# A change to a kernel

A Trainium2 kernel in Tile for eight cores. Each change is traced through the code before it is run; then its result is given, and at the end why.

## The inputs

From the reference program:

~~~python
D_MODEL = 2048
BATCH = 1
SEQ = 256
DEPTH = 1
N_META = 16
D_MIX = D_MODEL
D_SC = D_MIX // 2
D_CF = D_MIX - D_SC
SC_WIDTH = 3
CF_WIDTH = 31
D_IN = 3 * D_SC + 2 * D_CF
D_FF = 5632
FFN_RES_SCALE = 0.5
EPS = 1e-6
kernel_name = "hymba_parallel_shortconv_conformer_macaron"
_drawn_inputs = setup_float32
def setup_float32(seed: int = 0) -> dict:
    key = jax.random.key(0)
    ks = jax.random.split(key, 24)
    f32 = jnp.float32
    nrm = lambda k, shape, scale: (jax.random.normal(k, shape, f32) * scale).astype(f32)
    gain = lambda k, shape: 1.0 + 0.05 * jax.random.normal(k, shape, f32)
    L = DEPTH
    return {
        "x": jax.random.normal(ks[0], (BATCH, SEQ, D_MODEL), f32),
        "meta_tokens": nrm(ks[1], (N_META, D_MODEL), 1.0),
        "ffn1_norm": gain(ks[2], (L, D_MODEL)),
        "ffn1_w_gate": nrm(ks[3], (L, D_MODEL, D_FF), D_MODEL ** -0.5),
        "ffn1_w_up": nrm(ks[4], (L, D_MODEL, D_FF), D_MODEL ** -0.5),
        "ffn1_w_down": nrm(ks[5], (L, D_FF, D_MODEL), D_FF ** -0.5),
        "mix_norm": gain(ks[6], (L, D_MODEL)),
        "w_in": nrm(ks[7], (L, D_MODEL, D_IN), D_MODEL ** -0.5),
        "b_in": nrm(ks[8], (L, D_IN), 0.02),
        "conv_sc_w": nrm(ks[9], (L, SC_WIDTH, D_SC), SC_WIDTH ** -0.5),
        "conv_cf_w": nrm(ks[10], (L, CF_WIDTH, D_CF), CF_WIDTH ** -0.5),
        "conv_cf_b": nrm(ks[11], (L, D_CF), 0.02),
        "ln_cf_g": gain(ks[12], (L, D_CF)),
        "ln_cf_b": nrm(ks[13], (L, D_CF), 0.02),
        "w_out": nrm(ks[14], (L, D_MIX, D_MODEL), D_MIX ** -0.5),
        "ffn2_norm": gain(ks[15], (L, D_MODEL)),
        "ffn2_w_gate": nrm(ks[16], (L, D_MODEL, D_FF), D_MODEL ** -0.5),
        "ffn2_w_up": nrm(ks[17], (L, D_MODEL, D_FF), D_MODEL ** -0.5),
        "ffn2_w_down": nrm(ks[18], (L, D_FF, D_MODEL), D_FF ** -0.5),
        "final_norm": gain(ks[19], (D_MODEL,)),
    }
def setup_float32(seed=0):
    import zlib
    import numpy as np
    out = dict(_drawn_inputs(seed))
    spreads = {}
    factors = {'b_in': 2.828, 'conv_cf_b': 4.561, 'ln_cf_g': 2.959, 'ln_cf_b': 8.0, 'ffn2_norm': 3.503}
    for name, (base, spread) in spreads.items():
        noise = np.random.default_rng([zlib.crc32(name.encode()), seed]).standard_normal(out[name].shape)
        drawn = base * np.exp(spread * noise) if base else spread * noise
        out[name] = __import__('jax').numpy.asarray(drawn.astype(out[name].dtype))
    for name, factor in factors.items():
        out[name] = (out[name] * factor).astype(out[name].dtype)
    return out
def setup_inputs():
    return {k: jnp.asarray(v).astype(jnp.bfloat16) for k, v in setup_float32(0).items()}
~~~

## The kernel

This version passes the check below.

~~~python
from concourse import mybir
import concourse.bass as bass
import concourse.masks as masks
C = ("core_a", "core_b", "hbm")
G = [list(range(8))]
EPS = 1e-6
def input_shard_spec():
    col = (None, None, C)
    return {
        "x": col, "meta_tokens": (None, C), "ffn1_norm": (None, C),
        "ffn1_w_gate": col, "ffn1_w_up": col, "ffn1_w_down": col,
        "ffn2_w_gate": col, "ffn2_w_up": col, "ffn2_w_down": col,
        "w_out": col, "conv_sc_w": col, "conv_cf_w": col,
        "conv_cf_b": (None, C), "ln_cf_g": (None, C), "ln_cf_b": (None, C),
        "mix_norm": (None, C), "ffn2_norm": (None, C), "final_norm": (C,),
    }
def kernel(tc, ins, outs):
    nc = tc.nc
    bf = mybir.dt.bfloat16
    f32 = mybir.dt.float32
    AF = mybir.ActivationFunctionType
    OP = mybir.AluOpType
    ET = mybir.EngineType
    out = outs[0][:].flatten_outer_dims()
    T, TO, NM = 272, 256, 16
    V, A, P, PE, SP = nc.vector, nc.scalar, nc.gpsimd, nc.tensor, nc.sync
    ins = {k: v[:] for k, v in ins.items()}
    x = ins["x"][0]
    meta = ins["meta_tokens"]
    pid_s = nc.sync.partition_id()
    with (
        tc.sbuf_pool(name="sb", bufs=1) as sb,
        tc.sbuf_pool(name="tmp", bufs=2) as tmp,
        tc.psum_pool(name="pacc", bufs=5) as pacc,
        tc.psum_pool(name="ptp", bufs=1) as ptp,
        tc.psum_pool(name="pfin", bufs=2) as pfin,
    ):
        def st(shape, dt, name, tag=None):
            return sb.tile(shape, dt, name=name, tag=tag or name)
        def acc():
            return pacc.tile([128, 512], f32, name="acc")
        def tp(shape=(128, 512), dt=f32):
            return ptp.tile(list(shape), dt, name="tp")
        hA1 = [st([128, 8, T], bf, f"hA1_{j}") for j in range(6)]
        hA2 = [t[:, :, 0:TO] for t in hA1]
        xg1 = [st([128, 8, T], bf, f"xg1_{i}") for i in range(2)]
        xg2 = [t[:, :, 0:TO] for t in xg1]
        fin = [st([128, 8, 130], f32, f"fin_{i}") for i in range(2)]
        yA = [t[:, :, 0:TO // 2].bitcast(bf) for t in fin]
        stA = [st([128, 8, 4], f32, f"st_{i}") for i in range(4)]
        shared = [t[:] for t in hA1 + xg1 + fin + stA]
        with (
            tc.collective(replica_groups=G, shared_outs=shared, sems=27) as cc,
            tc.manual_schedule(engines={ET.PE, ET.SP, ET.DVE, ET.Activation, ET.Pool}),
        ):
            sems = list(cc.sems)
            def gather(dst, src, pattern="R p f -> S p R f"):
                s = sems.pop(0)
                inc = cc.remote_dma_broadcast_einops(dst, src, remote_sem=s, repeat=pattern)
                cc.wait_inc(s, inc, acquire=[dst])
            hist = []
            def dep(d, on):
                tc.add_manual_dep(
                    d.ins, on.ins.name,
                    mybir.DependencyInfo(mybir.DependencyClass.Sync, mybir.DependencyReason.DATA),
                    reason="pace")
            def wl(o, i, us=1.0, after=None):
                d = nc.sync.dma_start(out=o, in_=i)
                if after is not None:
                    dep(d, after)
                ahead = 0.0
                for prev, c in reversed(hist):
                    if ahead >= 2.4:
                        dep(d, prev)
                        break
                    ahead += c
                hist.append((d, us))
            xn = st([128, 2, 256], bf, "xn")
            xm = st([16, 256], bf, "xm")
            vA = st([2, 128], bf, "vA")
            vB = st([45, 128], bf, "vB")
            row = lambda n: ins[n].rearrange("o (k p) -> (o k) p", p=128)
            nc.sync.dma_start(out=xn[:], in_=x.rearrange("(t p) d -> p t d", p=128))
            nc.scalar.dma_start(out=vA[:], in_=row("ffn1_norm"))
            nc.scalar.dma_start(out=xm[:], in_=meta)
            def gu_load(pref, tagA):
                g = ins[pref + "_w_gate"][0].rearrange("(k p) f -> p k f", p=128)
                u = ins[pref + "_w_up"][0].rearrange("(k p) f -> p k f", p=128)
                gA = st([128, 16, 320], bf, pref + "gA", tagA + "g")
                uA = st([128, 16, 320], bf, pref + "uA", tagA + "u")
                gB = st([128, 16, 384], bf, pref + "gB", "gB") if pref == "ffn1" else None
                uB = st([128, 16, 384], bf, pref + "uB", "uB") if pref == "ffn1" else None
                return g, u, gA, uA, gB, uB
            W1 = gu_load("ffn1", "A1")
            def ldA(W, a, b, after=None):
                g, u, gA, uA, _, _ = W
                wl(gA[:, a:b], g[:, a:b, 0:320], 0.98, after)
                wl(uA[:, a:b], u[:, a:b, 0:320], 0.98, after)
            def ldB(W, a, b, after=None):
                g, u, _, _, gB, uB = W
                wl(gB[:, a:b], g[:, a:b, 320:704], 1.2, after)
                wl(uB[:, a:b], u[:, a:b, 320:704], 1.2, after)
            wl(W1[2][:, 0:2], W1[0][:, 0:2, 0:320], 0.5)
            wl(W1[2][:, 2:4], W1[0][:, 2:4, 0:320], 0.5)
            wl(W1[3][:, 0:4], W1[1][:, 0:4, 0:320], 0.98)
            mh = st([128, 4], f32, "mh")
            V.memset(mh[:], -0.5)
            jk = tmp.tile([128, 256], bf, name="jk")
            A.activation(jk[:, 0:4], mh[:], AF.Silu)
            A.dma_start(out=vB[0:2, :], in_=row("mix_norm"))
            A.dma_start(out=vB[2:4, :], in_=row("ffn2_norm"))
            A.dma_start(out=vB[9:40, :], in_=ins["conv_cf_w"][0])
            A.dma_start(out=vB[40:43, :], in_=ins["conv_sc_w"][0])
            A.dma_start(out=vB[43:44, :], in_=ins["ln_cf_g"])
            A.dma_start(out=vB[44:45, :], in_=ins["ln_cf_b"])
            bv = ins["b_in"].rearrange("o (g c) -> (o g) c", g=5)
            nc.sync.dma_start(out=vB[4:9, :], in_=bv[:, bass.ds(pid_s * 128, 128)])
            def down_load(pref):
                wd = ins[pref + "_w_down"][0].rearrange("(R f) c -> R f c", R=8)
                d = [st([128, 4, 256], bf, f"{pref}d0", "d0")]
                d += [st([128, 8, 256], bf, f"{pref}d{j + 1}", f"d{j + 1}") for j in range(5)]
                hv = wd[:, 0:64].rearrange("(k e) f c -> e f k c", e=2)
                wl(d[0][0:64], hv[0], 0.4)
                wl(d[0][64:128], hv[1], 0.4)
                for j in range(5):
                    v = wd[:, 64 + 128 * j:192 + 128 * j].rearrange("R p c -> p R c")
                    wl(d[j + 1][:, 0:4], v[:, 0:4], 0.8)
                    wl(d[j + 1][:, 4:8], v[:, 4:8], 0.8)
                return d
            idb = st([128, 128], bf, "idb")
            masks.make_identity(nc, idb[:])
            idf = st([128, 128], f32, "idf")
            masks.make_identity(nc, idf[:])
            onesf = st([128, 128], f32, "onesf")
            V.memset(onesf[:], 1.0)
            onesc = st([128, 1], bf, "onesc")
            V.memset(onesc[:], 1.0)
            onesb = st([1, 128], bf, "onesb")
            V.memset(onesb[:], 1.0)
            own = [st([128, 3], f32, f"own_{i}") for i in range(3)]
            for o in own:
                V.memset(o[:], 0.0)
            zp = st([128, 32 + T], bf, "zp")
            V.memset(zp[:, 0:32], 0.0)
            def powr(o):
                P.tensor_tensor(o, o, mh[:, 0:o.shape[1]], op=OP.pow)
            wz = st([128, T], bf, "wz")
            V.memset(wz[:], 0.0)
            wu = acc()
            def busy(n):
                for _ in range(n):
                    PE.matmul(wu[:, 0:T], wz[:, 0:128], wz[:], start=True, stop=True)
            busy(8)
            t = tp((128, 2), bf)
            PE.transpose(t[:], vA[:], idb[0:2, 0:2])
            g1c = st([128, 2], f32, "g1c")
            V.tensor_copy(g1c[:], t[:])
            xres = st([128, 2, T], f32, "xres")
            tt = []
            for i in range(2):
                t = pfin.tile([128, T], bf, name="pf")
                for h in range(2):
                    PE.transpose(t[:, 16 + 128 * h:144 + 128 * h], xn[:, h, i * 128:(i + 1) * 128], idb[:])
                PE.transpose(t[:, 0:16], xm[:, i * 128:(i + 1) * 128], idb[0:16, 0:16])
                xs = tmp.tile([128, T], bf, name="xs")
                last = V.tensor_scalar(xs[:], t[:], g1c[:, i:i + 1], None, op0=OP.mult)
                gather(xg1[i][:], xs[:])
                tt.append(t)
            busy(18)
            for h in range(2):
                A.activation(jk[:], xn[:, h, :], AF.Square, scale=2048 ** -0.5, accum_out=own[0][:, h:h + 1])
            A.activation(jk[0:16], xm[:], AF.Square, scale=2048 ** -0.5, accum_out=own[0][0:16, 2:3])
            V.tensor_scalar(own[0][:], own[0][:], EPS / 8, None, op0=OP.add)
            gather(stA[0][:, :, 0:3], own[0][:])
            wm1 = st([128, 16, 128], bf, "wmix1")
            wm2 = st([128, 16, 128], bf, "wmix2")
            def mixcopy(W, wm, a, b):
                V.tensor_copy(wm[:, a:b, 0:64], W[2][:, a:b, 0:64])
                V.tensor_copy(wm[:, a:b, 64:128], W[3][:, a:b, 0:64])
            vc = st([128, 45], f32, "vc")
            xresg = st([128, 2, T], f32, "xresg")
            hg = st([128, 2], f32, "hg")
            hb = st([128, 1], f32, "hb")
            id2 = st([128, 128], f32, "id2")
            dgc = st([128, 34, 128], bf, "dgc")
            def small_vectors():
                for i in range(2):
                    V.tensor_copy(xres[:, i, :], tt[i][:])
                t = tp((128, 45), bf)
                PE.transpose(t[:], vB[:], idb[0:45, 0:45])
                V.tensor_copy(vc[:], t[:])
                for i in range(2):
                    V.tensor_scalar(xresg[:, i, :], xres[:, i, :], vc[:, i:i + 1], None, op0=OP.mult)
                V.tensor_scalar(hg[:], vc[:, 0:2], 0.5, None, op0=OP.mult)
                V.tensor_scalar(hb[:], vc[:, 8:9], 0.5, None, op0=OP.mult)
                V.tensor_scalar(id2[:], idf[:], 2.0, None, op0=OP.mult)
                for k in range(16, 34):
                    A.activation(dgc[:, k, :], idb[:], AF.Copy, scale=vc[:, 9 + k:10 + k])
            wl(W1[2][:, 4:8], W1[0][:, 4:8, 0:320], 0.98)
            wl(W1[3][:, 4:8], W1[1][:, 4:8, 0:320], 0.98, last)
            for q in range(2, 4):
                ldA(W1, 4 * q, 4 * q + 4)
            for q in range(4):
                ldB(W1, 4 * q, 4 * q + 4)
            D1 = down_load("ffn1")
            Wi = st([128, 5, 2, 8, 128], bf, "Wi")
            wiv = ins["w_in"][0].rearrange("(r i p) (g c) -> p g i r c", i=2, p=128, g=5)
            def ldWi(order, after=None):
                for g, i in order:
                    wl(Wi[:, g, i], wiv[:, g, i, :, bass.ds(pid_s * 128, 128)], 1.46, after)
            ldWi(((3, 0), (4, 0), (3, 1)))
            bcf = st([1, 128], bf, "bcf")
            nc.sync.dma_start(out=bcf[:], in_=ins["conv_cf_b"])
            Wo = st([128, 16, 256], bf, "Wo")
            wov = ins["w_out"][0].rearrange("(k p) c -> p k c", p=128)
            W2 = gu_load("ffn2", "A2")
            CH = ((128, 0), (128, 128), (16, 256))
            CH2 = CH[:2]
            def stat_mm(t, src, chunks, m):
                for c in (0, 2, 1) if len(chunks) == 3 else (0, 1):
                    n, c0 = chunks[c]
                    PE.matmul(t[0:n, c:c + 1], src[:, m, c0:c0 + n], onesc[:], start=m == 0 and c == 0,
                              stop=m == 1 and c == 1)
            def stat_send(t, chunks, o, dst):
                si = V.tensor_scalar(o[:, 0:2], t[:, 0:2], EPS / 8, None, op0=OP.add)
                if len(chunks) > 2:
                    si = V.tensor_scalar(o[0:16, 2:3], t[0:16, 2:3], EPS / 8, None, op0=OP.add)
                nch = len(chunks)
                gather(dst[:, :, 0:nch], o[:, 0:nch])
                return si
            def stat_sum(src, chunks, name):
                nch = len(chunks)
                rr = tmp.tile([128, 4], f32, name="rr")
                V.reduce_sum(rr[:, 0:nch], src[:, :, 0:nch].rearrange("p r c -> p c r"), axis=mybir.AxisListType.X)
                powr(rr[:, 0:nch])
                t = tp()
                n_all = sum(n for n, _ in chunks)
                for c, (n, c0) in enumerate(chunks):
                    dg = st([128, 128], f32, f"{name}dg{c}", f"dg{c}")
                    V.tensor_scalar(dg[0:n, 0:n], idf[0:n, 0:n], rr[0:n, c:c + 1], None, op0=OP.mult)
                    PE.matmul(t[:, c0:c0 + n], onesf[0:n, :], dg[0:n, 0:n], start=True, stop=True)
                rb = st([128, n_all], f32, name, "rb")
                V.tensor_copy(rb[:], t[:, 0:n_all])
                return rb
            def silu(o, v):
                A.activation(o, v, AF.Silu)
            def half_out(a, rb, n, hA):
                tg = tmp.tile([128, T], f32, name="tg")
                V.tensor_tensor(tg[0:64, 0:n], a[0:64, 0:n], rb[0:64, 0:n], op=OP.mult)
                tu = tmp.tile([128, T], bf, name="tu")
                V.tensor_tensor(tu[0:64, 0:n], a[64:128, 0:n], rb[64:128, 0:n], op=OP.mult)
                sg = tmp.tile([128, T], bf, name="sg")
                silu(sg[0:64, 0:n], tg[0:64, 0:n])
                hh = tmp.tile([128, T], bf, name="hh")
                V.tensor_tensor(hh[0:64, 0:n], sg[0:64, 0:n], tu[0:64, 0:n], op=OP.mult)
                gather(hA[0][0:64], hh[0:64, 0:n])
            def half_move(hA):
                V.tensor_copy(hA[0][64:128, 0:8:2, :], hA[0][0:64, 1:8:2, :])
            def pair_out(ag, au, rb, n, dst):
                tg = tmp.tile([128, T], f32, name="tg")
                V.tensor_tensor(tg[:, 0:n], ag[:, 0:n], rb[:, 0:n], op=OP.mult)
                tu = tmp.tile([128, T], bf, name="tu")
                V.tensor_tensor(tu[:, 0:n], au[:, 0:n], rb[:, 0:n], op=OP.mult)
                sg = tmp.tile([128, T], bf, name="sg")
                silu(sg[:, 0:n], tg[:, 0:n])
                hh = tmp.tile([128, T], bf, name="hh")
                V.tensor_tensor(hh[:, 0:n], sg[:, 0:n], tu[:, 0:n], op=OP.mult)
                gather(dst[:], hh[:, 0:n])
            def lhsA(W, wm, m, k):
                if m == 0:
                    return wm[:, k, :]
                j, s = divmod(m - 1, 2)
                return W[2 + s][:, k, 64 + 128 * j:192 + 128 * j]
            korder = list(range(0, 16, 2)) + list(range(1, 16, 2))
            def gate_up(W, wm, xg, n, hA, mid, rbf, first):
                accG = [acc() for _ in range(5)]
                def mmG(m, ks):
                    for k in ks:
                        PE.matmul(accG[m][:, 0:n], lhsA(W, wm, m, k), xg[k % 2][:, k // 2, :],
                                  start=k == 0, stop=k == 15)
                if first:
                    plan = ((0, 2), (1, 3), range(4, 8), range(8, 12), range(12, 16))
                    copies = {0: (0, 4), 2: (4, 8), 3: (8, 16)}
                else:
                    plan = ((0, 2), (4, 6), (1, 3), (5, 7), range(8, 12), range(12, 16))
                    copies = {0: (0, 4), 1: (4, 8), 4: (8, 16)}
                for q, ks in enumerate(plan):
                    if q in copies:
                        k0, k1 = copies[q]
                        for k in range(k0, k1, 4):
                            mixcopy(W, wm, k, k + 4)
                    for m in (1, 3, 2, 4, 0) if first and q < len(plan) - 1 else range(5):
                        mmG(m, ks)
                    mid(q)
                    if q == (3 if first else 4):
                        rb = rbf()
                half_out(accG[0], rb, n, hA)
                for j in range(2):
                    pair_out(accG[1 + 2 * j], accG[2 + 2 * j], rb, n, hA[1 + j])
                if first:
                    for k in range(16):
                        V.tensor_scalar(dgc[:, k, :], idb[:], vc[:, 9 + k:10 + k], None, op0=OP.mult)
                groups = ((0, 1), (2,))
                for js in groups:
                    ab = {j: (acc(), acc()) for j in js}
                    step = 4 if len(js) > 1 else 16
                    for k0 in range(0, 16, step):
                        for j in js:
                            for s in range(2):
                                for k in range(k0, k0 + step):
                                    PE.matmul(ab[j][s][:, 0:n], W[4 + s][:, k, 128 * j:128 * j + 128],
                                              xg[k % 2][:, k // 2, :], start=k == 0, stop=k == 15)
                    if js[0] == 2:
                        half_move(hA)
                    for j in js:
                        pair_out(*ab[j], rb, n, hA[3 + j])
            gate_up(W1, wm1, xg1, T, hA1, lambda q: small_vectors() if q == 1 else None,
                    lambda: stat_sum(stA[0], ((128, 16), (128, 144), (16, 0)), "rb1"), True)
            kt = ([(1, r) for r in range(8)] + [(0, q) for q in range(4)] + [(j, r) for j in range(2, 6) for r in range(8)])
            def hop(hA, j, r):
                return hA[0][:, 2 * r, :] if j == 0 else hA[j][:, r, :]
            accD = [acc(), acc()]
            def mmD(m, q):
                j, r = kt[q]
                PE.matmul(accD[m][:, 0:T], D1[j][:, r, 128 * m:128 * m + 128], hop(hA1, j, r),
                          start=q == 0, stop=q == 43)
            for q in range(12):
                mmD(0, q)
                mmD(1, q)
            x1 = st([128, 2, T], f32, "x1")
            x1g = st([128, 2, T], f32, "x1g")
            sq = st([128, 2, T], bf, "sq")
            tst = tp()
            for m in range(2):
                for q in range(12, 44):
                    mmD(m, q)
                    if m == 1 and q == 30:
                        stat_mm(tst, sq, CH, 0)
                xs = tmp.tile([128, T], bf, name="xs")
                xsi = V.scalar_tensor_tensor(xs[:], accD[m][:, 0:T], hg[:, m:m + 1], xresg[:, m, :],
                                       op0=OP.mult, op1=OP.add)
                gather(xg1[m][:], xs[:])
                if m == 0:
                    ldWi(((4, 1),), xsi)
                V.scalar_tensor_tensor(x1[:, m, :], accD[m][:, 0:T], 0.5, xres[:, m, :],
                                       op0=OP.mult, op1=OP.add)
                A.activation(sq[:, m, :], x1[:, m, :], AF.Square, scale=2048 ** -0.5)
                V.tensor_scalar(x1g[:, m, :], x1[:, m, :], vc[:, 2 + m:3 + m], None, op0=OP.mult)
            accW = dict((m, acc()) for m in (3, 4, 1, 2, 0))
            def mmW(m, i, rs=range(8)):
                c0 = (16, 14, 14, 0, 0)[m]
                for r in rs:
                    PE.matmul(accW[m][:, c0:T], Wi[:, m, i, r, :], xg1[i][:, r, c0:T],
                              start=i == 0 and r == 0, stop=i == 1 and r == 7)
            mmW(3, 0)
            stat_mm(tst, sq, CH, 1)
            si = stat_send(tst, CH, own[1], stA[1])
            ldWi(((1, 0), (2, 0), (1, 1), (2, 1), (0, 0), (0, 1)), si)
            wl(Wo[:, 0:4], wov[:, 0:4], 0.8)
            wl(Wo[:, 4:8], wov[:, 4:8], 0.8)
            wl(Wo[:, 8:12], wov[:, 8:12], 0.8)
            mmW(4, 0)
            mmW(4, 1)
            rr = tmp.tile([128, 4], f32, name="rr")
            V.reduce_sum(rr[:, 0:3], stA[1][:, :, 0:3].rearrange("p r c -> p c r"), axis=mybir.AxisListType.X)
            powr(rr[:, 0:3])
            trb = tp()
            rb2 = st([128, T], f32, "rb2", "rb")
            for c in (2, 0, 1):
                n, c0 = CH[c]
                dg = st([128, 128], f32, f"rb2dg{c}", f"dg{c}")
                V.tensor_scalar(dg[0:n, 0:n], idf[0:n, 0:n], rr[0:n, c:c + 1], None, op0=OP.mult)
                PE.matmul(trb[:, c0:c0 + n], onesf[0:n, :], dg[0:n, 0:n], start=True, stop=True)
            mmW(3, 1)
            gv = st([128, T], f32, "gv")
            av = st([128, T], f32, "av", "xresg")
            for z0, z1 in ((0, 144), (144, T)):
                V.tensor_copy(rb2[:, z0:z1], trb[:, z0:z1])
                V.tensor_tensor(gv[:, z0:z1], accW[4][:, z0:z1], rb2[:, z0:z1], op=OP.mult)
                A.activation(gv[:, z0:z1], gv[:, z0:z1], AF.Tanh, bias=hb[:], scale=0.5)
                V.tensor_tensor(av[:, z0:z1], accW[3][:, z0:z1], rb2[:, z0:z1], op=OP.mult)
                V.tensor_scalar(gv[:, z0:z1], gv[:, z0:z1], 0.5, 0.5, op0=OP.mult, op1=OP.add)
                V.scalar_tensor_tensor(zp[:, 32 + z0:32 + z1], av[:, z0:z1], vc[:, 7:8], gv[:, z0:z1],
                                       op0=OP.add, op1=OP.mult)
            mmW(1, 0)
            lnp = st([128, 4], f32, "lnp")
            pzs = [acc(), acc()]
            for c in range(2):
                pz = pzs[c]
                for k in range(31):
                    PE.matmul(pz[:, 0:128], zp[:, 18 + k + 128 * c:146 + k + 128 * c], dgc[:, k, :],
                              start=k == 0, stop=False)
                PE.matmul(pz[:, 0:128], onesb[:], bcf[:], start=False, stop=True)
                A.activation(jk[:, 0:128], pz[:, 0:128], AF.Square, scale=1.0 / 32, accum_out=lnp[:, 2 + c:3 + c])
                lni = A.activation(jk[:, 128:256], pz[:, 0:128], AF.Copy, scale=1.0 / 1024, accum_out=lnp[:, c:c + 1])
            gather(stA[2][:], lnp[:])
            wl(Wo[:, 12:16], wov[:, 12:16], 0.8, lni)
            ldA(W2, 0, 4, lni)
            mmW(1, 1)
            mmW(2, 0)
            mmW(2, 1)
            ls = st([128, 4], f32, "ls")
            V.reduce_sum(ls[:], stA[2][:].rearrange("p r c -> p c r"), axis=mybir.AxisListType.X)
            vr = st([128, 2], f32, "vr")
            V.tensor_tensor(vr[:], ls[:, 0:2], ls[:, 0:2], op=OP.mult)
            V.tensor_tensor(vr[:], ls[:, 2:4], vr[:], op=OP.subtract)
            V.tensor_scalar(vr[:], vr[:], 0.0, EPS, op0=OP.max, op1=OP.add)
            powr(vr[:])
            cv = st([128, T], f32, "cv")
            V.tensor_tensor(cv[:, 14:T], accW[1][:, 14:T], rb2[:, 14:T], op=OP.mult)
            zn = st([128, 2, 128], bf, "zn")
            t = tp((128, TO), bf)
            yc = st([128, TO], bf, "yc")
            nb = st([128, 1], f32, "nb")
            V.tensor_scalar(nb[:], ls[:, 1:2], vr[:, 1:2], -1.0, op0=OP.mult, op1=OP.mult)
            V.tensor_scalar(zn[:, 0, :], pzs[0][:, 0:128], ls[:, 0:1], vr[:, 0:1], op0=OP.subtract, op1=OP.mult)
            A.activation(zn[:, 1, :], pzs[1][:, 0:128], AF.Identity, scale=vr[:, 1:2], bias=nb[:])
            mmW(0, 0)
            for c in range(2):
                PE.transpose(t[:, 128 * c:128 * c + 128], zn[:, c, :], idb[:])
            yci = A.activation(yc[:], t[:], AF.Silu, scale=vc[:, 43:44], bias=vc[:, 44:45])
            gather(yA[1], yc[:])
            vv = st([128, T], f32, "vv")
            V.tensor_tensor(vv[:, 14:T], accW[2][:, 14:T], rb2[:, 14:T], op=OP.mult)
            V.tensor_scalar(vv[:, 14:T], vv[:, 14:T], vc[:, 6:7], None, op0=OP.add)
            cvv = st([128, T], bf, "cvv")
            V.scalar_tensor_tensor(cvv[:, 14:T], cv[:, 14:T], vc[:, 5:6], vv[:, 14:T], op0=OP.add, op1=OP.mult)
            mmW(0, 1)
            ps = acc()
            for k in range(3):
                PE.matmul(ps[:, 0:TO], dgc[:, 31 + k, :], cvv[:, 14 + k:14 + k + TO], start=k == 0, stop=k == 2)
            bvv = st([128, TO], f32, "bvv", "cv")
            V.tensor_tensor(bvv[:], accW[0][:, 16:T], rb2[:, 16:T], op=OP.mult)
            ys = st([128, TO], bf, "ys")
            ysi = V.scalar_tensor_tensor(ys[:], bvv[:], vc[:, 4:5], ps[:, 0:TO], op0=OP.add, op1=OP.mult)
            gather(yA[0], ys[:])
            ldA(W2, 4, 8, ysi)
            wl(W2[2][:, 8:12], W2[0][:, 8:12, 0:320], 0.98)
            wl(W2[3][:, 8:12], W2[1][:, 8:12, 0:320], 0.98)
            accO = [acc(), acc()]
            def mmO(m, i):
                for r in range(8):
                    PE.matmul(accO[m][:, 0:TO], Wo[:, 8 * i + r, 128 * m:128 * m + 128], yA[i][:, r, :],
                              start=i == 1 and r == 0, stop=i == 0 and r == 7)
            mmO(0, 1)
            mmO(1, 1)
            x2 = st([128, 2, TO], f32, "x2", "xres")
            sq2 = st([128, 2, TO], bf, "sq2", "sq")
            tst = tp()
            for m in range(2):
                mmO(m, 0)
                xs = tmp.tile([128, T], bf, name="xs")
                xsi = V.scalar_tensor_tensor(xs[:, 0:TO], accO[m][:, 0:TO], vc[:, 2 + m:3 + m], x1g[:, m, 16:T],
                                       op0=OP.mult, op1=OP.add)
                gather(xg2[m][:], xs[:, 0:TO])
                V.tensor_tensor(x2[:, m, :], accO[m][:, 0:TO], x1[:, m, 16:T], op=OP.add)
                A.activation(sq2[:, m, :], x2[:, m, :], AF.Square, scale=2048 ** -0.5)
            gB2 = st([128, 16, 384], bf, "ffn2gB", "gB")
            uB2 = st([128, 16, 384], bf, "ffn2uB", "uB")
            W2 = W2[:4] + (gB2, uB2)
            ldA(W2, 12, 16, xsi)
            for q in range(4):
                ldB(W2, 4 * q, 4 * q + 4)
            pf = [pfin.tile([128, 512], f32, name="pf") for _ in range(2)]
            def residual(i):
                for h in range(2 - i):
                    PE.matmul(pf[h][:, 128 * i:128 * i + 128], x2[:, i, 128 * h:128 * h + 128], id2[:],
                              start=i == 0, stop=False)
            residual(0)
            def mid2(q):
                if q:
                    return
                stat_mm(tst, sq2, CH2, 0)
                stat_mm(tst, sq2, CH2, 1)
                stat_send(tst, CH2, own[2], stA[3])
                residual(1)
            gate_up(W2, wm2, xg2, TO, hA2, mid2,
                    lambda: stat_sum(stA[3], CH2, "rb3"), False)
            gfb = st([128, 256], bf, "gfb")
            nc.sync.dma_start(out=gfb[:], in_=ins["final_norm"].unsqueeze(0).to_broadcast([128, 256]))
            D2 = down_load("ffn2")
            def down(h, c0, c1, a):
                for q, (j, r) in enumerate(kt):
                    PE.matmul(a, hop(hA2, j, r)[:, 128 * h:128 * h + 128], D2[j][:, r, c0:c1],
                              start=False, stop=q == 43)
            fo = [st([128, 130], f32, f"fo{h}") for h in range(2)]
            jk2 = st([128, 256], bf, "jk2")
            fs = st([128, 3], f32, "fs")
            def down_out(h, c0, c1, a, col, n):
                V.scalar_tensor_tensor(fo[h][:, c0 // 2:c1 // 2].bitcast(bf), a, 0.5, gfb[:, c0:c1],
                                       op0=OP.mult, op1=OP.mult)
                A.activation(jk2[:, c0:c1], a, AF.Square, scale=0.5 * 2048 ** -0.5, accum_out=fs[:, n:n + 1])
                V.tensor_scalar(fo[h][:, col:col + 1], fs[:, n:n + 1], EPS / (8 if h == 0 else 16), None, op0=OP.add)
            down(0, 0, 256, pf[0][:, 0:256])
            down_out(0, 0, 256, pf[0][:, 0:256], 128, 0)
            gather(fin[0][:, :, 0:129], fo[0][:, 0:129])
            down(1, 0, 128, pf[1][:, 0:128])
            down_out(1, 0, 128, pf[1][:, 0:128], 128, 1)
            gather(fin[1][:, :, 0:64], fo[1][:, 0:64])
            pl = acc()[:, 0:128]
            PE.matmul(pl, x2[:, 1, 128:256], id2[:], start=True, stop=False)
            down(1, 128, 256, pl)
            down_out(1, 128, 256, pl, 129, 2)
            gather(fin[1][:, :, 64:130], fo[1][:, 64:130])
            oo = st([128, 2, 2048], bf, "oo", "Wo")
            for h in range(2):
                rs = tmp.tile([128, 1], f32, name="rs")
                V.reduce_sum(rs[:], fin[h][:, :, 128:129 + h], axis=mybir.AxisListType.XY)
                powr(rs[:])
                ov = oo[:, h, :].rearrange("p (r c) -> p r c", r=8)
                src = [fin[h][:, r0:r1, 0:128].bitcast(bf) for r0, r1 in ((0, 3), (3, 6), (6, 8))]
                V.tensor_scalar(ov[:, 0:3], src[0], rs[:], None, op0=OP.mult)
                A.activation(ov[:, 6:8], src[2], AF.Copy, scale=rs[:])
                V.tensor_scalar(ov[:, 3:6], src[1], rs[:], None, op0=OP.mult)
                for e, c0, c1 in ((nc.sync, 0, 768), (nc.scalar, 1536, 2048), (nc.sync, 768, 1536)):
                    e.dma_start(out=out[128 * h:128 * h + 128, c0:c1], in_=oo[:, h, c0:c1])
~~~

## The check

Each version is built for the chip and then run in the instruction-level simulator with its race detector on. The run must end, and the outputs must be finite and agree with the reference within bounds. A version can fail by a data race, a semaphore race, a deadlock, NaN or inf, wrong values, a read of memory that it has not written, or a refusal by the build. The simulator fills memory that was never written with NaN and refuses most reads of bytes that still belong to an earlier tile. Tile gives a tile its slot at its first write; tiles of one tag take their slots in the order in which the code first writes them, while other ready work may be reordered; a deadlock over slots is found when the kernel is built.

## Change 1, to the kernel above

~~~diff
--- before.py
+++ after.py
@@ -214,8 +214,8 @@
             Wo = st([128, 16, 256], bf, "Wo")
             wov = ins["w_out"][0].rearrange("(k p) c -> p k c", p=128)
             W2 = gu_load("ffn2", "A2")
-            CH = ((128, 0), (128, 128), (16, 256))
-            CH2 = CH[:2]
+            CH = ((128, 16), (128, 144), (16, 0))
+            CH2 = ((128, 0), (128, 128))
             def stat_mm(t, src, chunks, m):
                 for c in (0, 2, 1) if len(chunks) == 3 else (0, 1):
                     n, c0 = chunks[c]
@@ -289,11 +289,12 @@
                         k0, k1 = copies[q]
                         for k in range(k0, k1, 4):
                             mixcopy(W, wm, k, k + 4)
-                    for m in (1, 3, 2, 4, 0) if first and q < len(plan) - 1 else range(5):
+                    last = q == len(plan) - 1
+                    for m in (1, 3, 2, 4, 0) if first and not last else range(5):
                         mmG(m, ks)
+                        if last and m == 1:
+                            rb = rbf()
                     mid(q)
-                    if q == (3 if first else 4):
-                        rb = rbf()
                 half_out(accG[0], rb, n, hA)
                 for j in range(2):
                     pair_out(accG[1 + 2 * j], accG[2 + 2 * j], rb, n, hA[1 + j])
@@ -370,12 +371,14 @@
                 n, c0 = CH[c]
                 dg = st([128, 128], f32, f"rb2dg{c}", f"dg{c}")
                 V.tensor_scalar(dg[0:n, 0:n], idf[0:n, 0:n], rr[0:n, c:c + 1], None, op0=OP.mult)
-                PE.matmul(trb[:, c0:c0 + n], onesf[0:n, :], dg[0:n, 0:n], start=True, stop=True)
-            mmW(3, 1)
+                if c == 1:
+                    mmW(3, 1)
+                to = accW[0] if c == 1 else trb
+                PE.matmul(to[:, c0:c0 + n], onesf[0:n, :], dg[0:n, 0:n], start=True, stop=True)
             gv = st([128, T], f32, "gv")
             av = st([128, T], f32, "av", "xresg")
             for z0, z1 in ((0, 144), (144, T)):
-                V.tensor_copy(rb2[:, z0:z1], trb[:, z0:z1])
+                V.tensor_copy(rb2[:, z0:z1], (accW[0] if z0 else trb)[:, z0:z1])
                 V.tensor_tensor(gv[:, z0:z1], accW[4][:, z0:z1], rb2[:, z0:z1], op=OP.mult)
                 A.activation(gv[:, z0:z1], gv[:, z0:z1], AF.Tanh, bias=hb[:], scale=0.5)
                 V.tensor_tensor(av[:, z0:z1], accW[3][:, z0:z1], rb2[:, z0:z1], op=OP.mult)
@@ -436,7 +439,6 @@
             gather(yA[0], ys[:])
             ldA(W2, 4, 8, ysi)
             wl(W2[2][:, 8:12], W2[0][:, 8:12, 0:320], 0.98)
-            wl(W2[3][:, 8:12], W2[1][:, 8:12, 0:320], 0.98)
             accO = [acc(), acc()]
             def mmO(m, i):
                 for r in range(8):
@@ -458,7 +460,8 @@
             gB2 = st([128, 16, 384], bf, "ffn2gB", "gB")
             uB2 = st([128, 16, 384], bf, "ffn2uB", "uB")
             W2 = W2[:4] + (gB2, uB2)
-            ldA(W2, 12, 16, xsi)
+            wl(W2[3][:, 8:12], W2[1][:, 8:12, 0:320], 0.98, xsi)
+            ldA(W2, 12, 16)
             for q in range(4):
                 ldB(W2, 4 * q, 4 * q + 4)
             pf = [pfin.tile([128, 512], f32, name="pf") for _ in range(2)]
@@ -479,8 +482,9 @@
             gfb = st([128, 256], bf, "gfb")
             nc.sync.dma_start(out=gfb[:], in_=ins["final_norm"].unsqueeze(0).to_broadcast([128, 256]))
             D2 = down_load("ffn2")
-            def down(h, c0, c1, a):
-                for q, (j, r) in enumerate(kt):
+            def down(h, c0, c1, a, qs=range(44)):
+                for q in qs:
+                    j, r = kt[q]
                     PE.matmul(a, hop(hA2, j, r)[:, 128 * h:128 * h + 128], D2[j][:, r, c0:c1],
                               start=False, stop=q == 43)
             fo = [st([128, 130], f32, f"fo{h}") for h in range(2)]
@@ -491,10 +495,12 @@
                                        op0=OP.mult, op1=OP.mult)
                 A.activation(jk2[:, c0:c1], a, AF.Square, scale=0.5 * 2048 ** -0.5, accum_out=fs[:, n:n + 1])
                 V.tensor_scalar(fo[h][:, col:col + 1], fs[:, n:n + 1], EPS / (8 if h == 0 else 16), None, op0=OP.add)
-            down(0, 0, 256, pf[0][:, 0:256])
+            down(0, 0, 256, pf[0][:, 0:256], range(36))
+            down(1, 0, 128, pf[1][:, 0:128], range(20))
+            down(0, 0, 256, pf[0][:, 0:256], range(36, 44))
             down_out(0, 0, 256, pf[0][:, 0:256], 128, 0)
             gather(fin[0][:, :, 0:129], fo[0][:, 0:129])
-            down(1, 0, 128, pf[1][:, 0:128])
+            down(1, 0, 128, pf[1][:, 0:128], range(20, 44))
             down_out(1, 0, 128, pf[1][:, 0:128], 128, 1)
             gather(fin[1][:, :, 0:64], fo[1][:, 0:64])
             pl = acc()[:, 0:128]
~~~

### Trace

1. The hunks in order.
 - `CH` becomes `((128, 16), (128, 144), (16, 0))` and `CH2` is written out. This touches `sq`, `tst`, `own[1]`, `stA[1]`, `rr`, `trb` and `accW[0]`.
 - `gate_up`: `rb = rbf()` moves into the last plan entry, after `m == 1`. This touches the `tp`, `rr`, `dg*` and `rb` tags.
 - rb2 loop: `mmW(3, 1)` moves inside it, and chunk 1's broadcast goes to `accW[0]`, so that tile's first write and pacc slot come earlier.
 - zp loop: the second copy reads `accW[0]`.
 - The load of `W2[3][:, 8:12]` moves behind `xsi`, and `ldA(W2, 12, 16)` loses its `after`.
 - `down` takes `qs`, and the `pf[0]` and `pf[1]` groups interleave.

2. Does the new `CH` stay consistent between producer and consumer? `stat_mm` uses `src[:, m, c0:c0 + n]`: column 0 holds tokens 16..143, column 1 tokens 144..271, and column 2 tokens 0..15 on partitions 0..15. `stat_send` writes `o[:, 0:2]` and `o[0:16, 2:3]`, the same shapes as before. The rb2 loop spreads `rr[0:n, c]` over `c0:c0 + n` from the same `CH`. The ranges 0..16, 16..144 and 144..272 cover T = 272 exactly. `CH2` has the same values as the old `CH[:2]`, so FFN2 is unaffected.

3. PSUM bits in `tst`: the order is (0, 2, 1). `start` is true only at m = 0, c = 0, which clears the bank. Columns 2 and 1 then find clear bits and overwrite. At m = 1 all three accumulate. The columns are disjoint, which is the idiom the Trainium skill gives on its PSUM page for groups sharing a bank. Column 2 of `own[1]` below row 16 stays at the memset zero, so `powr` makes inf in `rr[16:128, 2]`. Those lanes are never read, since `rr[0:n, c:c + 1]` has n = 16 there. Chunk 2 had 16 rows before too, so this inf is not new.

4. Is every byte that the zp loop reads written? For z = 0..144 the source is `trb`; c = 2 writes 0..15 and c = 0 writes 16..143, which is complete. For z = 144..272 the source is `accW[0]`; c = 1 writes 144..271, which is complete. `rb2` is filled over 0..271 before `cv`, `vv` and `bvv` read it. The operands are fp32 PSUM into SBUF on VectorE, which is legal.

5. Does a start flag destroy anything? In `trb`, c = 0 with `start=True` clears bits but not data, so columns 0..15 survive. In `accW[0]` the broadcast is a single closed matmul. Later `mmW(0, 0)` begins with `start=i == 0 and r == 0`, so columns 16..271 are overwritten rather than added to the broadcast. `bvv` reads only 16..T. The order between the VectorE copy and that overwrite is a write-after-read on one tile, which Tile tracks. The copy also precedes zp, which the conv matmuls ahead of `mmW(0, 0)` on PE need.

6. pacc has 5 slots. First writes now run accD0, accD1, W3, W4, W0, W1, pz0, pz1, W2, ps, accO0, accO1. Can the early W0 starve a later tile?
 - W0 is the fifth; the last `ab` pair has been read by `pair_out` before hA1 reaches mmD.
 - W1 and pz0 need the accD slots, freed after the two `scalar_tensor_tensor` reads of each accD. xg1 depends on the first of these, and the second follows on VectorE without waiting on W1.
 - pz1 needs W3's or W4's slot. W3's last reader is `av` at z = 144..272, which needs W3 and the c = 1 broadcast, both earlier on PE, and rb2, which VectorE copies from that broadcast. pz1 is in any case behind zp.
 - W2 needs the other of these two slots; W4's is last read by the second `gv` multiply. That is also ahead of zp.
 - At that point W0, W1, pz0, pz1 and W2 fill all 5. The next new tile is ps, and W1 is freed by `cv`, which needs `mmW(1, 1)` and comes before `cvv` on VectorE. ps itself waits for `cvv`.
 - accO0 and accO1 follow with pz0, pz1 and W2 free: `zn` precedes `yc`, and W2 is freed by `vv` before `cvv`.
 No tile waits on a tile that waits on it, so the slots close without a cycle.

7. PE order in the loop: c = 2, c = 0, `mmW(3, 1)`, c = 1. `mmW(3, 1)` needs `xg1[1]` and the (3, 1) weights. `ldWi(((3, 0), (4, 0), (3, 1)))` loads those early, and `mmW(4, 1)` has already waited for `xg1[1]`. VectorE issues its three `dg` ops without any PE result from inside the loop. No loop of waits arises. The first VectorE copy reads `trb`'s bank while PE may be writing W3 or W0, which are different banks.

8. ptp has one slot: `tst` is read by `stat_send` before `trb` is first written, and `trb` is read before the bf16 `t` of the transposes, whose PE turn comes after the conv that needs zp. In FFN2, `tst` is consumed in `mid2(0)`, well before `stat_sum` takes its tile.

9. `gate_up`: does `rb` get bound on every call? For `first` there are 5 plan entries, so `last` holds at q = 4; otherwise there are 6 and it holds at q = 5. The loop then runs `range(5)`, because `not last` is false, so m = 1 occurs once with `last` true. `last` becomes a local of `gate_up`, and the outer `last` used by `wl(..., last)` is untouched. `rb` exists before `half_out`.

10. Could the moved `stat_sum` deadlock? On VectorE it follows the final `mixcopy` (k = 8..15, at q = 3 or q = 4), which PE needs for m = 0 at q = last. On PE, its diagonal matmuls follow m = 0 and m = 1, and m = 2..4 follow them. It waits on `stA[0]` or `stA[3]`, sent before: `gather(stA[0]...)` precedes `gate_up`, and `stat_send` runs in `mid2(0)`. Nothing sent later is needed. The accG banks hold open groups, but the diagonals go to the tp bank, so no accumulator bits are cleared.

11. Moved load: after `W2 = W2[:4] + (gB2, uB2)`, index 3 is still `uA` and index 1 still `u`, so the bytes k = 8..11 are the same. All of uA is covered: 0:4, 4:8, 8:12, 12:16. Its reader, `mixcopy` at q = 4, comes later. `xsi` needs Wo and yA, whose loads precede it on SP, so SP waiting on it closes no circle. `ldA(W2, 12, 16)` loses only a pacing edge; its destinations carry their own tag.

12. `down`: `kt` indices 0..7 are j = 1, 8..11 j = 0, 12..19 j = 2, 20..27 j = 3, 28..35 j = 4, 36..43 j = 5. For `pf[0]`, 0..35 then 36..43 gives 44 terms, stopping at 43. For `pf[1]`, 0..19 then 20..43 gives 44. Does interleaving break accumulation? Both use `start=False` and lie in separate [128, 512] fp32 tiles, one bank each. `residual(0)` started both; `residual(1)` filled `pf[0][:, 128:256]` on clear bits. `pl` keeps the default range after its own `start=True`.

13. Remote overwrite: `yA` aliases `fin`, so might a peer's `fin[0]` land while this core still reads `yA`? `fin[0]` is sent only after q = 36..43, which need `hA2[5]` from every core. Each core sends that after its own mmO reads. The order of the gathers and their count against 27 sems are unchanged.

14. Weighing: no certain or possible fault remains. The riskiest new access is the copy of `accW[0][:, 144:272]` and that tile's early slot. It closes by `PE.matmul(to[:, c0:c0 + n], ...)` writing exactly that range, by `start=i == 0 and r == 0` in `mmW`, and by the slot count of step 6. The forecast is a pass.

Verdict before the run: it passes the check (chance of passing: 90 in 100).

### Result

The version passed the check.

## Why change 1 passed

A near version read memory that it had not written, or went out of bounds:

~~~text
concourse.bass_interp.WorkerFailure: Worker process crashed during simulation: 1 (exit code 1), 2 (exit code 1), 3 (exit code 1), 4 (exit code 1), 5 (exit code 1), 6 (exit code 1), 7 (exit code 1), 8 (exit code 1)
Worker 1 raised RuntimeError: Attempt to read data for psum tensor tp_759 (id: 26) accessed memory that's potentially conflicting with
- tp_396 (line 43, id: 11)
(The other workers' errors are in this exception's `raised`, and on stderr.)
~~~

From that version to this one:

~~~diff
--- before.py
+++ after.py
@@ -215,6 +215,6 @@
             wov = ins["w_out"][0].rearrange("(k p) c -> p k c", p=128)
             W2 = gu_load("ffn2", "A2")
-            CH = ((128, 0), (128, 128), (16, 256))
-            CH2 = CH[:2]
+            CH = ((128, 16), (128, 144), (16, 0))
+            CH2 = ((128, 0), (128, 128))
             def stat_mm(t, src, chunks, m):
                 for c in (0, 2, 1) if len(chunks) == 3 else (0, 1):
~~~

The place most likely to break is the split of one broadcast over two tiles. With `to = accW[0] if c == 1 else trb`, chunk 1 goes to `accW[0]`, while the copy loop cuts at `(0, 144), (144, T)`. Each copy reads only bytes written in its own tile if chunk 1 is exactly 144..271. `CH = ((128, 16), (128, 144), (16, 0))` does that: `trb` gets 0..15 and 16..143, `accW[0]` gets 144..271.

The near version kept `((128, 0), (128, 128), (16, 256))` with the same split. Then `trb` received 0..127 and 256..271, and `accW[0]` 128..255. The copy `[:, 0:144]` read `trb` columns 128..143, which this tile never wrote. The message says this: a read of `tp_759` meets bytes of `tp_396`. `tp_759` is `trb`, since no other `tp()` tile of that version is read outside the columns written in it, and `tp_396` is the `tp()` tile of the first `stat_sum`, the only earlier one that wrote columns 128..143 (it wrote all 272); the tile between, `tst`, wrote only columns 0..2. The second copy would have read `accW[0]` columns 256..271 unwritten too; not run.

The starting kernel had the old `CH` too, but all three chunks went to `trb`, so both copies were covered. The rule is the checker's, given with the kernel, and the message applies it.

On a chip. No chip run of this version is shown, and a pass in the simulator leaves that open.

The trace in hindsight. The forecast was right. Step 4 decided it by matching each copy's range with the matmuls that write that tile, and the near version's message confirms that this is where the change could break. Step 11 has false words. Step 11: "xsi needs Wo and yA, whose loads precede it on SP"; only `Wo` is loaded there, while `yA` arrives through `gather(yA[1], yc[:])` and `gather(yA[0], ys[:])`. The absence of a circle still holds, since both gathers come earlier in the code and need nothing after `xsi`. Two statements are too loose: the moved part of uA in step 11 is read not by `mixcopy` alone but also by the m = 2 and m = 4 matmuls of q = 4 through `lhsA`, which come later too; and in step 6 the last `ab` pair is read before `hA1[5]` reaches `mmD`, not before all of `hA1` does, which is still ahead of W0. The pass settles the slot doubt of step 6: taking `accW[0]` early builds without a deadlock. Recounts agree: 44 terms per `down` accumulator, 27 gathers, chunks summing to 272.

To carry over. When one result is split over two tiles and copied out by ranges, list for each tile the columns written and the columns read; a chunk table that covered a single tile may straddle the new cut.
